# A change to a kernel

A Trainium2 kernel in raw Bass. Each change is traced through the code before it is run; then its result is given, and at the end why.

## The inputs

From the reference program:

~~~python
D_MODEL = 1024
BATCH = 1
SEQ = 256
DEPTH = 2
GRID_W = 64
CTX_LEN = 256
RET_HEADS = 4
RET_DK = 128
RET_DV = 256
RET_CHUNK = 128
RET_GAMMA_EXP0 = 5
NA_HEADS = 8
NA_DH = 64
NA_KH_MAX = 8
NA_KW = 16
FOU_GROUPS = 4
FOU_DG = 128
N_BRANCH = 3
D_FF = 2816
ROPE_BASE = 10000.0
LN_EPS = 1e-6
RET_QK_W = RET_HEADS * RET_DK
RET_V_W = RET_HEADS * RET_DV
NA_W = NA_HEADS * NA_DH
FOU_W = FOU_GROUPS * FOU_DG
SPLIT_SIZES = (RET_QK_W, RET_QK_W, RET_V_W, RET_V_W, NA_W, NA_W, NA_W, FOU_W, N_BRANCH * D_MODEL)
SPLIT_POINTS = tuple(sum(SPLIT_SIZES[:i + 1]) for i in range(len(SPLIT_SIZES) - 1))
D_IN = sum(SPLIT_SIZES)
DEEPNORM_ALPHA = (2 * DEPTH) ** 0.25
DEEPNORM_BETA = (8 * DEPTH) ** -0.25
kernel_name = 'hybrid_retention_natten_fnet_prefix_trunk'
~~~

The reference program's inputs, by name, type and shape:

~~~text
x: float32 [1, 256, 1024]
c: float32 [1, 1024]
ctx: float32 [1, 256, 1024]
c_ctx: float32 [1024]
ada_w: float32 [2, 1024, 9216]
ada_b: float32 [2, 9216]
ln_w: float32 [2, 3, 1024]
ln_b: float32 [2, 3, 1024]
ffa_w1: float32 [2, 1024, 2816]
ffa_w3: float32 [2, 1024, 2816]
ffa_w2: float32 [2, 2816, 1024]
mix_w_in: float32 [2, 1024, 8192]
ret_decay_logit: float32 [2, 2, 4]
ret_gn_w: float32 [2, 1024]
ret_gn_b: float32 [2, 1024]
ret_w_out: float32 [2, 1024, 1024]
na_rpb: float32 [2, 8, 15, 31]
na_w_out: float32 [2, 512, 1024]
fou_w_out: float32 [2, 512, 1024]
mix_w_o: float32 [2, 1024, 1024]
ffb_w1: float32 [2, 1024, 2816]
ffb_w3: float32 [2, 1024, 2816]
ffb_w2: float32 [2, 2816, 1024]
~~~

## The kernel

This version passes the check below. Parts that the changes do not touch are left out, as marked.

~~~python
import itertools
from contextlib import ExitStack
import concourse.bass as bass
from concourse import mybir
F32 = mybir.dt.float32
F32R = mybir.dt.float32r
ALU = mybir.AluOpType
ACT = mybir.ActivationFunctionType
AXX = mybir.AxisListType.X
P = 128
D = 1024
KD = D // P
SEQ = CTX = 256
TOK = SEQ + CTX
NT = TOK // P
LT = SEQ // P
DEPTH = 2
FF = 2816
KF = FF // P
GRID_W = 64
ROWS = SEQ // GRID_W
RH, DK, DV = 4, 128, 256
NH, DH = 8, 64
FG = 4
RPB_R, RPB_C = 15, 31
TAB = 128
EPS = 1e-6
ALPHA = float((2 * DEPTH) ** 0.25)
C_RQ, C_RK, C_RV, C_RG = 0, 512, 1024, 2048
C_NQ, C_NK, C_NV, C_FU, C_GT = 3072, 3584, 4096, 4608, 5120
RING = 4
TAIL = RING
UN = 1024
# ... lines 34 to 41 stand in the diff
        return [(p, 0, SEQ) for p in range(KF)]
# ... lines 43 to 52 stand in the diff
        nonlocal u
        at[name] = u
        u += n
    put("first", N_FIRST)
    for l in range(DEPTH):
        two = 2 if l < DEPTH - 1 else 1
        put(("w13", 3 * l), 2 * len(ffn_steps(3 * l)))
        put(("w2", 3 * l), 2 * KF)
        put(("ret_in", l), len(ret_steps(l)))
        put(("rv", l), 8)
        put(("fu", l), 4)
        put(("na_in", l), 2 * 4)
        put(("nv", l), 4)
# ... lines 66 to 71 left out
def trunk(nc, io, out):
    AT = plan()
    END = AT["end"]
    ctx = ExitStack()
    with ctx:
        def sem(name):
            return ctx.enter_context(nc.semaphore(name))
        def sb(name, shape, dt=F32, scope=ctx):
            return scope.enter_context(nc.sbuf_tensor(name, shape, dt))
        ps = ctx.enter_context(nc.psum_tensor("ps", [P, 8, 512], F32))
# ... lines 82 to 85 left out
        swap = sb("swap", [P, P])
        ropeC = sb("ropeC", [P, SEQ])
        ropeS = sb("ropeS", [P, SEQ])
# ... lines 89 to 120 left out
        with Scope() as s:
            rv = sb("rv", [P, NT, RH * DV], scope=s)
# ... lines 123 to 126 left out
        with Scope() as s:
            nkq = sb("nkq", [P, 2, 4, TOK], scope=s)
            nv = sb("nv", [P, NT, NH * DH], scope=s)
# ... lines 130 to 137 left out
        with Scope() as mix:
            rgz = sb("rgz", [P, KD, TOK], scope=mix)
            with Scope() as s:
                kq = sb("kq", [P, 8, TOK], scope=s)
# ... lines 142 to 145 left out
                rq2 = sb("rq2", [P, 2, SEQ], scope=s)
# ... lines 147 to 163 left out
        tab = nc.dram_tensor("rpb_table", [DEPTH, NH, RPB_R, TAB], F32).ap()
        loaded = [sem(f"loaded{i}") for i in range(RING)]
        w_rounded, w_split, unit_done = sem("w_rounded"), sem("w_split"), sem("unit_done")
# ... lines 167 to 171 left out
        ada_step, adab_turned, adab_copied, adab_ready = [sem(n) for n in ("ada_step", "adab_turned", "adab_copied", "adab_ready")]
        gbias_in, first_mm, ada_mm, gate_ready, mods_ready = [sem(n) for n in ("gbias_in", "first_mm", "ada_mm", "gate_ready", "mods_ready")]
        y_tile, ln_in, post_stat, post_rstd, x_ready = [sem(n) for n in ("y_tile", "ln_in", "post_stat", "post_rstd", "x_ready")]
# ... lines 175 to 178 left out
        in_copied, rv_copied, nv_copied = sem("in_copied"), sem("rv_copied"), sem("nv_copied")
        rg_sig, rg_silu = sem("rg_sig"), sem("rg_silu")
        rope_mm, rope_done = sem("rope_mm"), sem("rope_done")
        dec_arg, dec_exp, dec_ready = sem("dec_arg"), sem("dec_exp"), sem("dec_ready")
        rv_tile, nv_tile, r_score, r_prob, r_out, r_sq, r_var, r_vare, r_rstd, r_diag, r_spread, r_taken, r_used, r_fin = [
            sem(n) for n in ("rv_tile", "nv_tile", "r_score", "r_prob", "r_out", "r_sq", "r_var", "r_vare", "r_rstd", "r_diag", "r_spread", "r_taken", "r_used", "r_fin")]
# ... lines 185 to 190 left out
        g_sig, g_sum = sem("g_sig"), sem("g_sum")
        dve_step, pool_step = sem("dve_step"), sem("pool_step")
        stored = sem("stored")
        def tiles(i):
            return NT if i < SUBS - 2 else LT
        def htiles(i):
            return NT if i < SUBS - 1 else LT
        def post0(i):
            return sum(tiles(j) for j in range(i))
        def pre0(i):
            return sum(htiles(j) for j in range(i))
# ... lines 202 to 208 stand in the diff
        def in_banks(i):
            return [h_bank(i, t) + j for t in range(LT) for j in range(2)]
        def free_bank(i, n):
            return OUT_BANKS[i][n]
        def mid(l):
            return TOK if l < DEPTH - 1 else SEQ
        ffns = [i for i in range(SUBS) if i % 3 != 1]
        def ff0(i):
            return sum(len(ffn_steps(j)) for j in ffns if j < i)
        def half_step(i, p, half):
            if i == SUBS - 1 or p >= HEAD:
                return p
            return p if half == 0 else KF + p
        def stage0(i):
# ... lines 223 to 233 stand in the diff
        f_items = [[(gr, s) for gr in range(FG) for s in range(2 if l < DEPTH - 1 else 1)] for l in range(DEPTH)]
        r0 = [0, len(r_items[0])]
        n0 = [0, len(n_items[0])]
# ... lines 237 to 239 left out
        def streams(i):
            return 2 if tiles(i) == NT else 1
        def early(l):
            return 2 // (len(r_items[l]) // RH)
        def key_n(item):
            return TOK if item[1] == 0 else CTX
        def chunks(i):
            if i < 0:
                return [(0, 0)]
            return [(i, 2)] + ([(i + 1, 0), (i + 1, 1)] if i + 1 < SUBS else [])
# ... lines 250 to 260 left out
        def load_bias(queue, l, h):
            for r in range(ROWS):
                row = (l * NH + h) * RPB_R + 7 - r
                src = bass.AP(tab.tensor, offset=row * TAB, ap=[[1, GRID_W], [TAB, ROWS], [1, GRID_W]])
# ... lines 265 to 269 left out
        def _(sp):
            def unit(u, src):
                if u >= N_FIRST + RING:
                    sp.wait_ge(w_split, u - RING + 1)
                elif u >= RING:
                    sp.wait_ge(unit_done, u - RING + 1)
                s = u % RING
                k = src.shape[1]
                sp.dma_start(raw[:, s, :].rearrange("p (k n) -> p k n", k=k), src).then_inc(loaded[s], 16)
# ... lines 279 to 285 left out
            def gate_bias(i):
# ... lines 287 to 289 left out
                sp.dma_start(gbias[:], io["ada_b"][i // 3, c:c + D].partition_broadcast(P)).then_inc(gbias_in, 16)
# ... lines 291 to 297 left out
            def ln_params(i):
                if i % 3 == 1:
                    sp.wait_ge(unit_done, AT["wo", i // 3])
# ... lines 301 to 305 left out
            def ffn(i):
# ... lines 307 to 312 left out
                pace = FFN_ADA if i + 1 < SUBS else LAST_ADA
# ... lines 314 to 326 left out
            def mixer(l):
# ... lines 328 to 330 left out
                for n, (r, lo, hi) in enumerate(ret_steps(l)):
                    c0 = C_RG if r < KD else C_RK - KD * P if r < 12 else C_RQ - 12 * P
# ... lines 333 to 350 left out
                for h in range(2, NH):
                    sp.wait_ge(n_max, n0[l] + len(n_items[l]) // NH * (h - 1))
# ... lines 353 to 373 left out
            for t in range(LT):
                sp.wait_ge(x_ready, post0(SUBS - 1) + t + 1)
# ... lines 376 to 378 left out
        def _(act):
            A = nc.scalar
            def rounded(u):
# ... lines 382 to 385 left out
                act.wait_ge(unit_done, u - RING + 1)
                A.activation(wh[:, s, :], raw[:, s, :], ACT.Copy).then_inc(w_rounded, 1)
            def normalise(i, t):
                act.wait_ge(pre_rstd, pre0(i) + t + 1)
                if t >= LT:
                    act.wait_ge(h_lo, pre0(i) + t - LT + 1)
                A.activation(tB[:, t % 2], x[:, t], ACT.Identity, scale=mv[:, 1, t, 2:3],
                             bias=mv[:, 1, t, 3:4]).then_inc(pre_norm, 1)
            def modulate(i, t):
                act.wait_ge(mods_ready, 2 * (i + 1))
                act.wait_ge(h_turned, pre0(i) + t + 1)
                b = h_bank(i, t)
                y = ps[:, b:b + 2].rearrange("p a n -> p (a n)").rearrange("p (k n) -> p k n", k=KD)
                s = t // LT
                for k in range(KD):
                    ins = A.activation(tB[:, t % 2, k * P:(k + 1) * P], y[:, k], ACT.Identity, scale=modT[:, i % 2, 1, k, s:s + 1],
                                       bias=modT[:, i % 2, 0, k, s:s + 1])
                ins.then_inc(h_mod, 1)
                act.wait_ge(h_mod, pre0(i) + t + 1)
                A.activation(hh[:, :, t * P:(t + 1) * P], tB[:, t % 2].rearrange("p (k n) -> p k n", k=KD),
                             ACT.Copy).then_inc(h_hi, 1)
            def stage(i, u, src, n, q):
                sh_ = (stage_m if i % 3 == 1 else stage_f)[0]
                half, k0 = divmod(q, n)
                if q >= TAIL:
                    act.wait_ge(unit_done, u + q - TAIL + 1)
# ... lines 412 to 415 left out
                A.activation(sh_[:, q % TAIL], src[:, k0, half * SEQ:(half + 1) * SEQ], ACT.Copy).then_inc(stage_hi, 1)
# ... lines 417 to 429 left out
            def begin(i, u):
# ... lines 431 to 439 left out
                else:
                    for t in range(LT):
                        normalise(i, t)
                        for j in range(2):
                            rounded(u + 2 * t + j)
                modulate(i, 0)
                modulate(i, 1)
            def ffn(i):
                u, m = AT["w13", i], ff0(i)
                B, steps = in_banks(i), ffn_steps(i)
                for q, (p, lo, hi) in enumerate(steps):
                    v, j = u + 2 * q, q % 2
                    if i == 0:
                        if q == 0:
                            normalise(i, 2)
# ... lines 455 to 474 stand in the diff
                f, b = 2 * l * RH + h, (2 * l + 1) * RH + h
                act.wait_ge(dec_arg, RH * l + h + 1)
                if RH * l + h >= 1:
# ... lines 478 to 481 left out
            def retention(l):
# ... lines 483 to 486 left out
                for t in range(len(items)):
# ... lines 488 to 490 left out
                    A.activation(rq2[:], ps[:, 4 + t % 3].rearrange("p (a n) -> p a n", a=2), ACT.Square).then_inc(r_sq, 1)
# ... lines 492 to 516 left out
                        A.copy(ah[:, pr, 0:N], ps[:, 4 + pr % 2, 0:N]).then_inc(n_hi, 1)
            def mixer(l):
                i, N = 3 * l + 1, mid(l)
# ... lines 520 to 531 stand in the diff
                act.dma_start(dft_d[:], io["k_dft_d"]).then_inc(dft_in, 16)
                act.dma_start(dft_n[:], io["k_dft_n"]).then_inc(dft_in, 16)
                for p in range(4):
                    act.wait_ge(in_copied, 4 + in0[l] + max(n for n, (r, a, b) in enumerate(ret_steps(l)) if r // 2 == p) + 1)
# ... lines 536 to 541 left out
                u = AT["rv", l]
# ... lines 543 to 548 left out
                for t, (gr, s) in enumerate(f_items[l]):
                    act.wait_ge(f_two, f0[l] + t + 1)
                    A.copy(fh[:, gr, s * SEQ:(s + 1) * SEQ], ps[:, 6 + t % 2, 0:SEQ]).then_inc(f_hi, 1)
# ... lines 552 to 558 left out
                for t in range(NT):
                    act.wait_ge(*((nv_tile, (NT - 1) * l + t + 1) if t < NT - 1 else (unit_done, u + 4)))
                    A.copy(nv[:, t], ps[:, t]).then_inc(nv_copied, 1)
# ... lines 562 to 565 left out
                def gate(v, mm, w):
                    act.wait_ge(unit_done, v + 2 * w + 1)
                    act.wait_ge(g_sum, 40 * l + 5 * mm + 2 * w + 1)
                    A.activation(sg[:, w, 0:N], ps[:, (0, 2, 5)[w], 0:N], ACT.Sigmoid).then_inc(g_sig, 1)
                for mm in range(KD):
# ... lines 571 to 578 left out
                    if mm == KD - 1:
                        act.wait_ge(unit_done, v + 4)
# ... lines 581 to 584 left out
            act.sem_inc(g_sig, 3)
# ... lines 586 to 598 left out
            for dst, name in ((flip, "k_flip"), (swap, "k_swap"), (ropeC, "k_rope_c"), (ropeS, "k_rope_s"), (wmask, "k_wmask")):
                act.dma_start(dst[:], io[name]).then_inc(const_in, 16)
# ... lines 601 to 604 left out
            act.wait_ge(pad_in, 16 * DEPTH)
            for l in range(DEPTH):
                act.dma_start(tab[l].rearrange("h r c -> (h r) c"), pad[:, l, :]).then_inc(tab_in, 16)
            act.wait_ge(tab_in, 16 * DEPTH)
# ... lines 609 to 621 left out
        def _(pool):
# ... lines 623 to 628 left out
            def rstd(which, t, done):
# ... lines 630 to 637 left out
                G.tensor_scalar(m[:, 3:4], m[:, 3:4], -1.0, None, ALU.mult).then_inc(done, 1)
# ... lines 639 to 665 left out
        def _(dve):
# ... lines 667 to 701 left out
            def take_mods(s, w, bank, scale):
# ... lines 703 to 706 left out
                V.scalar_tensor_tensor(out=modT[:, s % 2, w, :, 0:ns], in0=y[:, :, 0:ns], scalar=scale, in1=b, op0=ALU.mult,
                                       op1=ALU.add).then_inc(mods_ready, 1)
            def turned_mods(i, w):
# ... lines 710 to 720 left out
                V.tensor_tensor(m, m, b, ALU.add).then_inc(mods_ready, 1)
            def next_mods(i, w, bank):
                dve.wait_ge(ada_mm, ada_sums(i + 1) - 1 + w)
                take_mods(i + 1, w, bank, float(DV))
            def stats(src, which, t, done):
                for k in range(2):
                    ins = V.bn_stats(st[:, which, t % 2, 6 * k:6 * k + 6], src[:, k * 512:(k + 1) * 512])
                link(ins)
                V.bn_aggr(mv[:, which, t, 0:2], st[:, which, t % 2, 0:12]).then_inc(done, 1)
            def residual(i, t):
# ... lines 731 to 742 stand in the diff
                link(V.scalar_tensor_tensor(out=a, in0=x[:, t], scalar=ALPHA, in1=a, op0=ALU.mult, op1=ALU.add))
                stats(a, 0, t, post_stat)
            def front(i, t):
                a = tA[:, t % 2]
                dve.wait_ge(post_rstd, post0(i - 1) + t + 1)
                link(V.scalar_tensor_tensor(out=a, in0=a, scalar=mv[:, 0, t, 0:1], in1=lnw[:], op0=ALU.subtract, op1=ALU.mult))
                V.scalar_tensor_tensor(out=x[:, t], in0=a, scalar=mv[:, 0, t, 2:3], in1=lnb[:], op0=ALU.mult,
                                       op1=ALU.add).then_inc(x_ready, 1)
                if i < SUBS and t < htiles(i):
                    dve.wait_ge(x_ready, post0(i - 1) + t + 1)
                    stats(x[:, t], 1, t, pre_stat)
            def rest(i, t):
                dve.wait_ge(h_hi, pre0(i) + t + 1)
                V.tensor_tensor(hl[:, :, t * P:(t + 1) * P], tB[:, t % 2].rearrange("p (k n) -> p k n", k=KD),
                                f(hh[:, :, t * P:(t + 1) * P]), ALU.subtract).then_inc(h_lo, 1)
            def first_norm():
                ada(-1, 0)
                dve.wait_ge(x_in, 16 * NT)
# ... lines 761 to 765 left out
                dve.wait_ge(adab_turned, DEPTH)
                V.tensor_copy(adaT[:].rearrange("p l r -> p (l r)"), ps[:, 6, 0:DEPTH * 72]).then_inc(adab_copied, 1)
                dve.wait_ge(adab_copied, 1)
                for l in range(DEPTH):
# ... lines 770 to 772 left out
                dve.wait_ge(unit_done, N_FIRST)
# ... lines 774 to 776 left out
                for j in range(RING):
                    split(N_FIRST + j)
                for t in range(LT):
# ... lines 780 to 785 stand in the diff
                        for t in range(LT):
                            rest(i, t)
                    return
                residual(i, 0)
                residual(i, 1)
                front(i, 0)
                front(i, 1)
                if i < SUBS:
                    for j in range(RING):
                        split(u + j)
                    for t in range(LT):
                        rest(i, t)
            def stage(i, src, n, q):
# ... lines 799 to 803 left out
            def down(i, u, src, n):
                for q in range(TAIL, n * (2 if both(i) else 1)):
                    split(u + q)
                    stage(i, src, n, q)
                    if both(i):
                        k0 = q - n
                        if k0 == 4:
                            residual(i + 1, 0)
                        if k0 == (6 if n == KF else 5):
                            residual(i + 1, 1)
                        if k0 == (8 if n == KF else 6):
                            front(i + 1, 0)
                        if k0 == (10 if n == KF else 7):
                            front(i + 1, 1)
                        if k0 == 16:
                            rest(i + 1, 0)
                        if k0 == 18:
                            rest(i + 1, 1)
            def ffn(i):
# ... lines 823 to 829 stand in the diff
                    if i == 0:
# ... lines 831 to 847 stand in the diff
                    V.tensor_tensor(g[:, p, lo:hi], sgb, ps[:, B[2 * j + 1], lo:hi], ALU.mult).then_inc(ff_mul, 1)
                    if q == gate_step:
                        for st in range(streams(i)):
                            b0 = free_bank(i, st)
                            take_gates(i, st, (b0, b0 + 1))
                    if i + 1 < SUBS and q in (17, 22):
                        turned_mods(i, (q - 17) // 5)
                    for _ in range(pace[q]):
                        ada(i, n)
# ... lines 857 to 866 stand in the diff
                ff_, bb = 2 * l * RH + h, (2 * l + 1) * RH + h
                d = dec[:, h % 2, 0:2]
                link(V.tensor_scalar(d, dist[:, 0], small[:, 5, ff_:ff_ + 1], None, ALU.mult))
                V.scalar_tensor_tensor(out=d, in0=dist[:, 1], scalar=small[:, 5, bb:bb + 1], in1=d, op0=ALU.mult,
# ... lines 871 to 875 left out
            def retention(l):
                items, b = r_items[l], r0[l]
                per = len(items) // RH
                def probs(t):
# ... lines 880 to 889 left out
                    V.scalar_tensor_tensor(out=rp[:, t % 2, 0:n], in0=y, scalar=float(DK ** -0.5), in1=dec[:, h % 2, 0:n],
                                           op0=ALU.mult, op1=ALU.mult).then_inc(r_prob, 1)
# ... lines 892 to 908 left out
                def finish(t):
# ... lines 910 to 915 left out
                    V.tensor_tensor(w, w, ro[:], ALU.mult).then_inc(r_fin, 1)
# ... lines 917 to 932 left out
            def attention(l, N):
                items, b = n_items[l], n0[l]
                per = len(items) // NH
                def invert(t):
# ... lines 937 to 940 left out
                    V.tensor_scalar(jd[:, t % 3], flip[:] if items[t][1] == 0 else ident[:], nmax[:, t % 3, 3:4], None,
                                    ALU.mult).then_inc(n_jd, 1)
                def maximum(t):
# ... lines 944 to 951 left out
                    V.tensor_scalar(nmax[:, t % 3, 1:2], nmax[:, t % 3, 0:1], -1.0, None, ALU.mult).then_inc(n_max, 1)
# ... lines 953 to 963 left out
            def copy_in(dst, u, idx):
                dve.wait_ge(unit_done, u + 1)
                V.tensor_copy(dst, ps[:, idx % 4, 0:dst.shape[-1]]).then_inc(in_copied, 1)
            def mixer(l):
# ... lines 968 to 994 stand in the diff
                    V.tensor_tensor(w, w, rp[:, p % 2].rearrange("p a n -> p (a n)").rearrange("p (a n) -> p a n", a=2)[:, :, 0:N],
                                    ALU.mult).then_inc(rg_silu, 1)
                decays(l)
                u = AT["rv", l]
                for k in range(KD - TAIL):
                    split(u + 4 + k)
                for t in range(NT):
                    if t < NT - 1:
                        dve.wait_ge(rv_tile, (NT - 1) * l + t + 1)
                    else:
                        dve.wait_ge(unit_done, u + KD)
# ... lines 1006 to 1008 left out
                    link(V.tensor_scalar(m, m, 1.0 / DV, None, ALU.mult))
# ... lines 1010 to 1015 left out
                for t in range(len(f_items[l]) + 1):
# ... lines 1017 to 1021 left out
                    if t >= 1:
                        gr, s = f_items[l][t - 1]
                        dve.wait_ge(f_hi, f0[l] + t)
                        V.tensor_tensor(fl[:, gr, s * SEQ:(s + 1) * SEQ], ps[:, 6 + (t - 1) % 2, 0:SEQ],
                                        f(fh[:, gr, s * SEQ:(s + 1) * SEQ]), ALU.subtract).then_inc(f_lo, 1)
# ... lines 1027 to 1031 left out
                for j in range(4):
                    split(u + 4 + j + 4)
                    dve.wait_ge(unit_done, u + 4 + j + 1)
# ... lines 1035 to 1039 left out
                    ins.then_inc(in_copied, 1)
# ... lines 1041 to 1052 left out
                for mm in range(KD):
                    v, q = u + 5 * mm, 5 + 40 * l + 5 * mm
                    z = rgz[:, mm, 0:N]
                    def gated(w, out, bank, uu):
                        dve.wait_ge(g_sig, 3 + 24 * l + 3 * mm + w + 1)
                        dve.wait_ge(unit_done, v + uu)
                        V.tensor_tensor(out, sg[:, w, 0:N], ps[:, bank, 0:N], ALU.mult).then_inc(g_sum, 1)
# ... lines 1060 to 1064 left out
                    for n, (w, bank) in enumerate(((1, 3), (2, 4))):
                        if n:
                            split(v + 8)
                            if mm == KD - 1:
                                for t in range(TAIL):
                                    stage(i, rgz, KD, t)
                        gated(w, sg[:, w, 0:N], bank, 4)
                        dve.wait_ge(g_sum, q + 2 + 2 * n)
                        V.tensor_tensor(z, z, sg[:, w, 0:N], ALU.add).then_inc(g_sum, 1)
                        dve.wait_ge(g_sum, q + 3 + 2 * n)
# ... lines 1075 to 1081 stand in the diff
                down(i, AT["wo", l], rgz, KD)
            dve.sem_inc(ff_mul, 2)
            dve.sem_inc(in_copied, 4)
# ... lines 1085 to 1087 left out
            V.tensor_tensor(c2[:], c2[:], c2s, ALU.mult).then_inc(c_silu, 1)
# ... lines 1089 to 1093 left out
            link(V.tensor_tensor(small[:, 2], small[:, 1], small[:, 3], ALU.mult))
            link(V.tensor_tensor(small[:, 3], small[:, 2], small[:, 2], ALU.mult))
            link(V.tensor_scalar(small[:, 4], small[:, 3], 1.0 / 15, None, ALU.mult))
# ... lines 1097 to 1112 left out
        def _(pe):
            T = nc.tensor
# ... lines 1115 to 1120 left out
            def form_a(u, bank, src, n, kts=KD, row=0, last=True, n0=0):
                s = u % RING
                if row == 0:
                    ready(u)
                for kt in range(kts):
                    c = (row + kt) * P
                    ins = three(ps[:, bank, n0:n], (wh[:, s, c:c + P], wl[:, s, c:c + P]),
                                (src[0][:, kt, n0:n], src[1][:, kt, n0:n]), kt == 0, kt == kts - 1)
                if last:
                    ins.then_inc(unit_done, 1)
            def first(u):
# ... lines 1132 to 1136 left out
                ins.then_inc(unit_done, 1)
            def ada_gates(i, st, banks):
                pe.wait_ge(ada_step, ada_ops[ada0(i) + KD])
                for h in range(2):
                    T.matmul(ps[:, banks[h], :], mean256[:], acc[:, st, h * 512:(h + 1) * 512], start=True, stop=True).then_inc(ada_mm, 1)
            def ada_mods(i, w, bank):
                pe.wait_ge(ada_step, ada_ops[ada0(i) + (w + (2 if i >= 0 else 1)) * KD])
                for k in range(KD):
                    for st in range(htiles(i + 1) // LT):
                        c = 2 * (w * KD + k) + st
                        ins = T.matmul(ps[:, bank, c:c + 1], acc[:, st, k * P:(k + 1) * P], mean256[:, 0:1], start=True, stop=True)
                ins.then_inc(ada_mm, 1)
# ... lines 1149 to 1154 left out
            def turn(i, t):
                b = h_bank(i, t)
                pe.wait_ge(pre_norm, pre0(i) + t + 1)
                for k in range(KD):
                    ins = T.transpose(ps[:, b + k // 4, (k % 4) * P:(k % 4 + 1) * P], tB[:, t % 2, k * P:(k + 1) * P], ident[:])
                ins.then_inc(h_turned, 1)
            def down(i, u, n):
                sh_, sl_ = stage_m if i % 3 == 1 else stage_f
                l = i // 3
                def product(q, t, first=False, last=False):
                    s, c = (u + q) % RING, t % LT * P
                    a = (sh_[:, q % TAIL, c:c + P], sl_[:, q % TAIL, c:c + P])
                    for h in range(2):
                        w = slice(h * 512, (h + 1) * 512)
                        ins = three(ps[:, OUT_BANKS[i][t] + h, :], a, (wh[:, s, w], wl[:, s, w]), first, last)
                    return ins
                def staged(q):
                    pe.wait_ge(w_split, u + q + 1)
# ... lines 1173 to 1200 stand in the diff
                        if k0 == 10:
                            turn(i + 1, 0)
                        if k0 == 12:
                            turn(i + 1, 1)
# ... lines 1205 to 1214 stand in the diff
                pe.wait_ge(h_lo, pre0(i) + LT)
                for q, (p, lo, hi) in enumerate(ffn_steps(i)):
                    v, j = u + 2 * q, q % 2
                    if hi == TOK and lo == 0:
# ... lines 1219 to 1226 stand in the diff
                            ada_gates(i, st, (b0, b0 + 1))
                    if i + 1 < SUBS and q == 17:
                        pe.wait_ge(gate_ready, gate_halves(i + 1))
                        ada_turns(i, 0)
                    if i + 1 < SUBS and q == 22:
                        pe.wait_ge(mods_ready, 2 * i + 3)
                        ada_turns(i, 1)
                    form_a(v + 1, B[2 * j + 1], src, hi, n0=lo)
                pe.wait_ge(gate_ready, gate_halves(i + 1))
# ... lines 1236 to 1242 stand in the diff
                    for kk in range(kt_per):
                        kt = k * kt_per + kk
                        a = (hh[:, kt, t * P:(t + 1) * P], hl[:, kt, t * P:(t + 1) * P])
                        for h in range(width_ // 512):
                            w = slice(kk * 512 + h * 512, kk * 512 + (h + 1) * 512)
                            ins = three(ps[:, t * (width_ // 512) + h, :], a, (wh[:, s, w], wl[:, s, w]),
                                        kt == 0, kt == KD - 1)
# ... lines 1250 to 1259 stand in the diff
                        ins = product(k, t)
                        if t == NT - 1:
                            ins.then_inc(unit_done, 1)
                        elif k == n - 1:
                            ins.then_inc(tile_done, 1)
                    if t in between:
                        between[t]()
            def retention(l):
                items, b = r_items[l], r0[l]
                def scores(t):
# ... lines 1270 to 1272 left out
                    for j, kt in enumerate(range(NT) if s == 0 else range(LT, NT)):
                        ins = T.matmul(ps[:, 2 * (t % 2) + j // 2, (j % 2) * SEQ:(j % 2 + 1) * SEQ],
# ... lines 1275 to 1302 left out
                pe.wait_ge(rv_copied, NT * l + 1)
                scores(0)
                pe.wait_ge(rv_copied, NT * (l + 1))
                for t in range(len(items) + 2):
# ... lines 1307 to 1314 left out
                    if t == len(items):
                        pe.wait_ge(r_prob, b + t)
                        pe.wait_ge(in_copied, in0[l] + 1 + RET[l])
                        form_a(AT["fu", l], 0, (hh, hl), mid(l))
            def attention(l):
                items, b = n_items[l], n0[l]
                per = len(items) // NH
                def scores(t):
# ... lines 1323 to 1327 left out
                    T.matmul(ps[:, SCORE_BANKS[t % 3], 0:key_n(items[t])], nkq[p0:p0 + DH, 1, h // 2, c:c + P],
                             nkq[p0:p0 + DH, 0, h // 2, s * SEQ:TOK], start=True, stop=True).then_inc(n_score, 1)
# ... lines 1330 to 1337 left out
                def values(t):
# ... lines 1339 to 1345 left out
                    for j, kt in enumerate(kts):
                        ins = T.matmul(ps[p0:p0 + DH, 4 + pr % 2, c:c + P], nv[:, kt, h * DH:(h + 1) * DH],
# ... lines 1348 to 1356 left out
            def mixer(l):
                i, N, src = 3 * l + 1, mid(l), (hh, hl)
                c0 = in0[l] + 1
                def inputs(u, idx, n):
# ... lines 1361 to 1398 stand in the diff
                            pe.wait_ge(dft_in, 32 * (l + 1))
                        for a in range(2):
                            c = s * SEQ + a * P
                            ins = T.matmul(ps[:, 4 + t % 2, a * SEQ:(a + 1) * SEQ], fu[:, gr, c:c + P], dft_d[:], start=True, stop=True)
                        ins.then_inc(f_one, 1)
                    if t >= 1:
# ... lines 1405 to 1408 left out
                        for a in range(2):
                            for part in range(2):
                                ins = T.matmul(ps[:, 6 + v % 2, 0:SEQ], fA[:, v % 2, a, part * P:(part + 1) * P],
# ... lines 1412 to 1422 stand in the diff
                attention(l)
                u = AT["merge", l]
                for mm in range(KD):
# ... lines 1426 to 1441 stand in the diff
                    form_a(v + 3, 3, (ah, al), N, kts=4, last=False)
# ... lines 1443 to 1449 stand in the diff
                first(u)
            pe.wait_ge(ident_in, 16)
            pe.wait_ge(adab_in, 16 * DEPTH)
            for l in range(DEPTH):
                T.transpose(ps[:, 6, l * 72:(l + 1) * 72], adarow[:, l, :], ident[0:72, 0:72]).then_inc(adab_turned, 1)
            for u in range(RING, N_FIRST):
                first(u)
            turn(0, 0)
            turn(0, 1)
            ada_mods(-1, 0, 1)
            pe.wait_ge(mods_ready, 2)
            pe.wait_ge(adab_copied, 1)
            for l in range(DEPTH):
# ... lines 1463 to 1465 left out
def constants():
# ... lines 1467 to 1474 left out
    swap = np.zeros((P, P), f32)
    C, S = np.zeros((P, SEQ), f32), np.zeros((P, SEQ), f32)
# ... lines 1477 to 1495 left out
    both = np.stack([np.cos(ang) * s, -np.sin(ang) * s], 1).astype(f32)
# ... lines 1497 to 1510 left out
def kernel(**inputs):
# ... lines 1512 to 1516 left out
    both = [("na_fou_w_out", np.concatenate([inputs["na_w_out"], inputs["fou_w_out"]], axis=1))]
# ... lines 1518 to 1525 left out
~~~

## The check

Each version is built for the chip and then run in the instruction-level simulator with its race detector on. The run must end, and the outputs must be finite and agree with the reference within bounds. A version can fail by a data race, a semaphore race, a deadlock, NaN or inf, wrong values, a read of memory that it has not written, or a refusal by the build. The simulator fills memory that was never written with NaN and refuses most reads of bytes that still belong to an earlier tile.

## Change 1, to the kernel above

~~~diff
--- before.py
+++ after.py
@@ -34,8 +34,8 @@
 SUBS = 3 * DEPTH
 AR = 2
 HEAD = 7
-FFN_ADA = (0,) * HEAD + (2, 1, 2, 1, 2) * 3 + (0,) * HEAD
-LAST_ADA = (2, 1, 2, 1, 2) + (0,) * (KF - 5)
+FFN_ADA = (0,) * HEAD + (2, 2, 2, 2, 0) * 3 + (0,) * HEAD
+LAST_ADA = (1,) * KD + (0,) * (KF - KD)
 N_FIRST = KD
 def ffn_steps(i):
     if i == SUBS - 1:
@@ -43,10 +43,16 @@
     return ([(p, 0, SEQ) for p in range(HEAD)] + [(p, 0, TOK) for p in range(HEAD, KF)] +
             [(p, SEQ, TOK) for p in range(HEAD)])
 def ret_steps(l):
-    first = [(r, 0, SEQ) for r in (*range(KD), *range(12, 16))] + [(r, 0, TOK) for r in range(8, 12)]
-    if l == DEPTH - 1:
-        return first
-    return first + [(r, SEQ, TOK) for r in (*range(KD), *range(12, 16))]
+    first = [(r, 0, SEQ) for r in (*range(KD), *range(12, 16), *range(8, 12))]
+    return first + [(r, SEQ, TOK) for r in ((*range(KD), *range(12, 16)) if l < DEPTH - 1 else ())] + [(r, SEQ, TOK) for r in range(8, 12)]
+def ret_slots(l):
+    out, j = [], 0
+    for n, (r, lo, hi) in enumerate(ret_steps(l)):
+        out.append(("unit", n, r, lo, hi))
+        if KD + 2 <= n < KD + 10:
+            out.append(("rope", j, ret_steps(l)[n - 2][0] - KD))
+            j += 1
+    return out
 def plan():
     at, u = {}, 0
     def put(name, n):
@@ -202,7 +208,7 @@
         def both(i):
             return tiles(i) == NT
         def y_tiles(i):
-            return sum(not both(j) for j in range(i))
+            return i
         OUT_BANKS = ((6, 0, 2, 4), (6, 0, 2, 4), (2, 4, 6, 0), (6, 0, 2, 4), (6, 0), (2, 4))
         def h_bank(i, t):
             return OUT_BANKS[i - 1][t] if i else (2, 4, 6, 0)[t]
@@ -223,11 +229,7 @@
             return sum((KF if j % 3 != 1 else KD) * (2 if both(j) else 1) for j in range(i))
         RET = [len(ret_steps(l)) for l in range(DEPTH)]
         in0 = [0, RET[0] + 12]
-        rope_rows = [[(n, r - KD) for n, (r, a, b) in enumerate(ret_steps(l)) if r >= KD and a == 0] for l in range(DEPTH)]
-        X_UNITS = 12
-        def rope_at(l, n):
-            late = [max(m + 1, X_UNITS) for m, k in rope_rows[l]]
-            return [j for j in range(8) if late[j] == n]
+        X_UNITS = 16
         r_items = [[(h, s) for h in range(RH) for s in range(2 if l < DEPTH - 1 else 1)] for l in range(DEPTH)]
         n_items = [[(h, s, q) for h in range(NH) for s in range(2 if l < DEPTH - 1 else 1) for q in range(LT)]
                    for l in range(DEPTH)]
@@ -455,20 +457,16 @@
                             normalise(i, 3)
                         if q in (1, 2):
                             modulate(i, q + 1)
-                    elif htiles(i) == NT:
-                        if q == 4:
-                            normalise(i, 2)
-                        if q == 5:
-                            normalise(i, 3)
-                            modulate(i, 2)
-                        if q == 6:
-                            modulate(i, 3)
+                    elif htiles(i) == NT and q in (3, 5):
+                        normalise(i, 2 + q // 4)
                     if q >= len(steps) - TAIL:
                         stage(i, AT["w2", i], g, KF, q - (len(steps) - TAIL))
                     rounded(v + 4)
                     act.wait_ge(unit_done, v + 1)
                     act.wait_ge(ff_mul, m + q + 1)
                     A.activation(sgf[:, j, lo:hi], ps[:, B[2 * j], lo:hi], ACT.Sigmoid).then_inc(ff_sig, 1)
+                    if i and htiles(i) == NT and q in (3, 5):
+                        modulate(i, 2 + q // 4)
                     rounded(v + 5)
                 down(i, AT["w2", i], g, KF)
             def decay(l, h):
@@ -520,12 +518,13 @@
                 u = AT["ret_in", l]
                 for j in range(RET[l]):
                     rounded(u + 4 + j)
+                    if j == 6:
+                        normalise(i, 2)
                     if j == 7:
-                        normalise(i, 2)
-                    if j == 9:
+                        modulate(i, 2)
+                    if j == 8:
                         normalise(i, 3)
-                        modulate(i, 2)
-                    if j == 11:
+                    if j == 12:
                         modulate(i, 3)
                 act.wait_ge(h_lo, pre0(i + 1))
                 act.dma_start(dist[:], io["k_dist"]).then_inc(dist_in, 16)
@@ -731,12 +730,10 @@
                 k, a, b = i - 1, tA[:, t % 2], OUT_BANKS[i - 1][t]
                 u, n = (AT["wo", k // 3], KD) if k % 3 == 1 else (AT["w2", k], KF)
                 dve.wait_ge(ln_in, 32 * i)
-                if both(k):
-                    dve.wait_ge(unit_done, u + n * (1 + t // LT))
-                elif t == 0:
+                if t == (LT if both(k) else 0):
                     dve.wait_ge(y_tile, y_tiles(k) + 1)
                 else:
-                    dve.wait_ge(unit_done, u + n)
+                    dve.wait_ge(unit_done, u + n * (1 + t // LT))
                 dve.wait_ge(gate_ready, gate_halves(i))
                 link(V.scalar_tensor_tensor(out=a, in0=ps[:, b:b + 2].rearrange("p a n -> p (a n)"),
                                             scalar=1.0 if k % 3 == 1 else 0.5, in1=gateB[:, t // LT], op0=ALU.mult, op1=ALU.mult))
@@ -780,6 +777,7 @@
                     rest(0, t)
             def begin(i, u):
                 if both(i - 1):
+                    residual(i, 2)
                     for j in range(RING):
                         split(u + j)
                     if i % 3 == 2:
@@ -823,7 +821,7 @@
                 u, m = AT["w13", i], ff0(i)
                 B, steps = in_banks(i), ffn_steps(i)
                 n_ada, n = KD * len(chunks(i)), 0
-                pace, gate_step = (FFN_ADA, 12) if i + 1 < SUBS else (LAST_ADA, 5)
+                pace, gate_step = (FFN_ADA, 12) if i + 1 < SUBS else (LAST_ADA, 9)
                 for q, (p, lo, hi) in enumerate(steps):
                     v, j = u + 2 * q, q % 2
                     sgb = sgf[:, j, lo:hi]
@@ -831,17 +829,19 @@
                         if q in (4, 5):
                             rest(i, q - 2)
                     elif htiles(i) == NT:
-                        if q in (0, 1):
-                            residual(i, q + 2)
-                        if q in (2, 3):
-                            front(i, q)
-                        if q in (6, 7):
-                            rest(i, q - 4)
+                        if q == 0:
+                            residual(i, 3)
+                        if q in (1, 3):
+                            front(i, 2 + q // 2)
+                        if q == 4:
+                            rest(i, 2)
                     if q >= len(steps) - TAIL:
                         stage(i, g, KF, q - (len(steps) - TAIL))
                     split(v + 4)
                     dve.wait_ge(ff_sig, m + q + 1)
                     V.tensor_tensor(sgb, sgb, ps[:, B[2 * j], lo:hi], ALU.mult).then_inc(ff_gate, 1)
+                    if i and htiles(i) == NT and q == 6:
+                        rest(i, 3)
                     split(v + 5)
                     dve.wait_ge(ff_gate, m + q + 1)
                     dve.wait_ge(unit_done, v + 2)
@@ -857,10 +857,10 @@
                         n += 1
                 assert n == n_ada
                 down(i, AT["w2", i], g, KF)
-            def rope(l, j):
-                t = kq[:, rope_rows[l][j][1], 0:SEQ]
+            def rope(l, j, k, bank):
+                t = kq[:, k, 0:SEQ]
                 dve.wait_ge(rope_mm, 8 * l + j + 1)
-                V.tensor_tensor(rq2[:, j % 2], ps[:, 4 + j % 2, 0:SEQ], ropeS[:], ALU.mult)
+                V.tensor_tensor(rq2[:, j % 2], ps[:, bank, 0:SEQ], ropeS[:], ALU.mult)
                 link(V.tensor_tensor(t, t, ropeC[:], ALU.mult))
                 V.tensor_tensor(t, t, rq2[:, j % 2], ALU.add).then_inc(rope_done, 1)
             def dec_first(l, h):
@@ -968,27 +968,26 @@
                 i, N = 3 * l + 1, mid(l)
                 u = AT["ret_in", l]
                 B = in_banks(i)
-                for n, (r, lo, hi) in enumerate(ret_steps(l)):
+                for n, slot in enumerate(ret_slots(l)):
+                    bank = B[n % 4]
+                    if slot[0] == "rope":
+                        rope(l, slot[1], slot[2], bank)
+                        continue
+                    _, n, r, lo, hi = slot
                     if n == 0:
-                        residual(i, 2)
+                        residual(i, 3)
                     if n == 2:
-                        residual(i, 3)
-                    if n == 4:
                         front(i, 2)
-                    if n == 6:
+                    if n == 5:
                         front(i, 3)
-                    if n == 11:
+                    if n == 10:
                         rest(i, 2)
-                    if n == 12:
+                    if n == 14:
                         rest(i, 3)
                     split(u + n + 4)
                     dst = rgz[:, r, lo:hi] if r < KD else kq[:, r - KD, lo:hi]
                     dve.wait_ge(unit_done, u + n + 1)
-                    V.tensor_copy(dst, ps[:, B[n % 4], lo:hi]).then_inc(in_copied, 1)
-                    for j in rope_at(l, n):
-                        rope(l, j)
-                for j in rope_at(l, RET[l]):
-                    rope(l, j)
+                    V.tensor_copy(dst, ps[:, bank, lo:hi]).then_inc(in_copied, 1)
                 for p in range(4):
                     dve.wait_ge(rg_sig, 4 * l + p + 1)
                     w = rgz[:, 2 * p:2 * p + 2, 0:N]
@@ -1075,7 +1074,7 @@
                     if mm == 3:
                         next_mods(i, 0, 6)
                     if mm == 7:
-                        next_mods(i, 1, 7)
+                        next_mods(i, 1, 2)
                     else:
                         for n in range(2):
                             ada(i, MERGE_ADA + 2 * mm + n)
@@ -1173,28 +1172,15 @@
                     pe.wait_ge(stage_lo, stage0(i) + q + 1)
                 if i % 3 == 1:
                     pe.wait_ge(g_sum, 5 + 40 * l + 5 * (KD - 1) + 1)
-                if not both(i):
-                    for q in range(n - TAIL):
-                        staged(q)
-                        for t in range(LT):
-                            ins = product(q, t, first=q == 0)
-                        ins.then_inc(unit_done, 1)
-                    for t in range(LT):
-                        for q in range(n - TAIL, n):
-                            if t == 0:
-                                staged(q)
-                            ins = product(q, t, last=q == n - 1)
-                            if t:
-                                ins.then_inc(unit_done, 1)
-                            elif q == n - 1:
-                                ins.then_inc(y_tile, 1)
-                    return
-                for q in range(2 * n):
+                    pe.wait_ge(mods_ready, 2 * (i + 1) + 1)
+                total = 2 * n if both(i) else n
+                for q in range(total - TAIL):
                     half, k0 = divmod(q, n)
                     staged(q)
                     if q == n:
                         if i % 3 == 1:
                             pe.wait_ge(g_sum, 5 + 40 * (l + 1))
+                            pe.wait_ge(mods_ready, 2 * (i + 2))
                         else:
                             pe.wait_ge(ff_mul, 2 + ff0(i) + len(ffn_steps(i)))
                     if n == KF and half:
@@ -1205,10 +1191,20 @@
                     for t in range(LT * half, LT * half + LT):
                         ins = product(q, t, first=k0 == 0, last=k0 == n - 1)
                     ins.then_inc(unit_done, 1)
+                t0 = LT if both(i) else 0
+                for t in range(t0, t0 + LT):
+                    for q in range(total - TAIL, total):
+                        if t == t0:
+                            staged(q)
+                        ins = product(q, t, last=q == total - 1)
+                        if t > t0:
+                            ins.then_inc(unit_done, 1)
+                        elif q == total - 1:
+                            ins.then_inc(y_tile, 1)
             def ffn(i):
                 u, m = AT["w13", i], ff0(i)
                 B, src = in_banks(i), (hh, hl)
-                gate_step = 12 if i + 1 < SUBS else 5
+                gate_step = 12 if i + 1 < SUBS else 9
                 if i % 3 == 2:
                     turn(i, 0)
                     turn(i, 1)
@@ -1219,8 +1215,8 @@
                         pe.wait_ge(h_lo, pre0(i + 1))
                     pe.wait_ge(ff_mul, m + q + 1)
                     form_a(v, B[2 * j], src, hi, n0=lo)
-                    if htiles(i) == NT and q in ((1, 2) if i == 0 else (4, 5)):
-                        turn(i, q + 1 if i == 0 else q - 2)
+                    if htiles(i) == NT and q in ((1, 2) if i == 0 else (3, 5)):
+                        turn(i, q + 1 if i == 0 else 2 + q // 4)
                     if q == gate_step:
                         for st in range(streams(i)):
                             b0 = free_bank(i, st)
@@ -1236,7 +1232,7 @@
                 if i + 1 < SUBS:
                     pe.wait_ge(mods_ready, 2 * (i + 2))
                 down(i, AT["w2", i], KF)
-            def token_form(u, n, width_, tile_done, between={}):
+            def token_form(u, n, width_, tile_done, order, banks_free, between={}):
                 kt_per = UN // width_
                 def product(k, t):
                     s = (u + k) % RING
@@ -1250,10 +1246,14 @@
                     return ins
                 for k in range(n - TAIL):
                     ready(u + k)
-                    for t in range(NT):
+                    for t in order:
+                        if k == 0:
+                            banks_free(t)
                         ins = product(k, t)
                     ins.then_inc(unit_done, 1)
                 for t in range(NT):
+                    if n == TAIL:
+                        banks_free(t)
                     for k in range(n - TAIL, n):
                         if t == 0:
                             ready(u + k)
@@ -1361,38 +1361,45 @@
                     for j in range(4):
                         pe.wait_ge(in_copied, c0 + idx + j)
                         form_a(u + j, j, src, n)
-                def rope(j):
-                    m, k = rope_rows[l][j]
-                    pe.wait_ge(in_copied, c0 + 3 + m + 1)
-                    if j >= 2:
-                        pe.wait_ge(rope_done, 8 * l + j - 1)
-                    T.matmul(ps[:, 4 + j % 2, 0:SEQ], swap[:], kq[:, k, 0:SEQ], start=True, stop=True).then_inc(rope_mm, 1)
                 u = AT["ret_in", l]
-                B = in_banks(i)
+                B, slots = in_banks(i), ret_slots(l)
                 pe.wait_ge(h_lo, pre0(i) + LT)
-                for n, (r, lo, hi) in enumerate(ret_steps(l)):
+                for m, slot in enumerate(slots):
+                    if m >= 4:
+                        before = slots[m - 4]
+                        if before[0] == "unit":
+                            pe.wait_ge(in_copied, c0 + 3 + before[1] + 1)
+                        else:
+                            pe.wait_ge(rope_done, 8 * l + before[1] + 1)
+                    if slot[0] == "rope":
+                        _, j, k = slot
+                        pe.wait_ge(in_copied, c0 + 3 + KD + j + 1)
+                        T.matmul(ps[:, B[m % 4], 0:SEQ], swap[:], kq[:, k, 0:SEQ], start=True, stop=True).then_inc(rope_mm, 1)
+                        continue
+                    _, n, r, lo, hi = slot
                     if n == X_UNITS:
                         pe.wait_ge(h_lo, pre0(i + 1))
-                    pe.wait_ge(in_copied, c0 + n)
-                    form_a(u + n, B[n % 4], src, hi, n0=lo)
-                    if n in (8, 10):
-                        turn(i, n // 2 - 2)
-                    for j in rope_at(l, n):
-                        rope(j)
-                for j in rope_at(l, RET[l]):
-                    rope(j)
-                pe.wait_ge(in_copied, c0 + 3 + RET[l])
-                pe.wait_ge(rope_done, 8 * (l + 1))
-                token_form(AT["rv", l], KD, D, rv_tile)
+                    form_a(u + n, B[m % 4], src, hi, n0=lo)
+                    if n == 7:
+                        turn(i, 2)
+                    if n == 11:
+                        turn(i, 3)
+                def rv_banks(t):
+                    if t in (0, 3):
+                        pe.wait_ge(in_copied, c0 + 3 + RET[l])
+                        pe.wait_ge(rope_done, 8 * (l + 1))
+                def nv_banks(t):
+                    pe.wait_ge(in_copied, c0 + 3 + RET[l] + 8 + t + 1)
+                token_form(AT["rv", l], KD, D, rv_tile, (1, 2, 0, 3), rv_banks)
                 retention(l)
                 for j in range(1, 4):
                     pe.wait_ge(in_copied, c0 + RET[l] + j)
                     form_a(AT["fu", l] + j, j, src, N)
-                pe.wait_ge(in_copied, c0 + 3 + RET[l] + 4)
                 pe.wait_ge(r_fin, r0[l] + len(r_items[l]))
                 for t in range(len(f_items[l]) + 1):
                     if t < len(f_items[l]):
                         gr, s = f_items[l][t]
+                        pe.wait_ge(in_copied, c0 + 3 + RET[l] + gr + 1)
                         if t >= 2:
                             pe.wait_ge(f_onec, f0[l] + t - 1)
                         else:
@@ -1412,11 +1419,11 @@
                                                dft_n[:, a, part, :], start=a + part == 0, stop=a + part == 2)
                         ins.then_inc(f_two, 1)
                 u = AT["na_in", l]
+                pe.wait_ge(in_copied, c0 + 3 + RET[l] + 4)
                 inputs(u, RET[l] + 4, TOK)
                 inputs(u + 4, RET[l] + 8, N)
-                pe.wait_ge(in_copied, c0 + 3 + RET[l] + 12)
                 pe.wait_ge(f_lo, f0[l] + len(f_items[l]))
-                token_form(AT["nv", l], 4, 512, nv_tile,
+                token_form(AT["nv", l], 4, 512, nv_tile, range(NT), nv_banks,
                            {1 + st: lambda st=st: ada_gates(i, st, (6 - 2 * st, 7 - 2 * st)) for st in range(streams(i))})
                 pe.wait_ge(nv_copied, NT * (l + 1))
                 pe.wait_ge(gate_ready, gate_halves(i + 1))
@@ -1426,16 +1433,14 @@
                     v, sgn, smn = u + 5 * mm, 24 * l + 3 * mm, 40 * l + 5 * mm
                     pe.wait_ge(g_sig, sgn + 1)
                     form_a(v, 0, src, N)
-                    if mm == 3:
-                        ada_mods(i, 0, 6)
-                    if mm == 7:
-                        ada_mods(i, 1, 7)
                     pe.wait_ge(g_sum, smn + 1)
                     if mm == 0:
                         pe.wait_ge(o_lo, 2 * (l + 1))
                     form_a(v + 1, 1, (oh, ol), N)
                     pe.wait_ge(g_sig, sgn + 2)
                     form_a(v + 2, 2, src, N)
+                    if mm == 3:
+                        ada_mods(i, 0, 6)
                     pe.wait_ge(g_sum, smn + 4)
                     if mm == 0:
                         pe.wait_ge(n_lo, 4 * (l + 1))
@@ -1443,7 +1448,7 @@
                     form_a(v + 3, 4, (fh, fl), N, kts=4, row=4)
                     pe.wait_ge(g_sig, sgn + 3)
                     form_a(v + 4, 5, src, N)
-                pe.wait_ge(mods_ready, 2 * (i + 2))
+                ada_mods(i, 1, 2)
                 down(i, AT["wo", l], KD)
             pe.wait_ge(c_silu, 1)
             for u in range(RING):
~~~

### Trace

1. Hunks in order.
- `FFN_ADA`, `LAST_ADA`: pacing of the ada chunks.
- `ret_steps` puts q and k rows last of the first pass; new `ret_slots` interleaves ropes into the unit bank rotation.
- `y_tiles(i)` returns i; `rope_rows`/`rope_at` go; `X_UNITS` is 16.
- ScalarE ffn and mixer: `normalise`/`modulate` move (tB, hh).
- `residual`: second-half tile 2 waits on `y_tile`. `begin`: new `residual(i, 2)`.
- VectorE ffn: residual/front/rest move; gate step 9 in the last ffn.
- VectorE rope and mixer: rope reads a rotating bank; `next_mods(i, 1, 2)` instead of bank 7.
- TensorE `down`: one tail for all sublayers; waits on `mods_ready`.
- TensorE ffn turns at q 3 and 5; `token_form` gains `order` and `banks_free`.
- TensorE mixer: slots, `rv_banks`, `nv_banks`, later fu waits; `ada_mods(i, 0, 6)` moves after `form_a(v + 2, ...)`; `ada_mods(i, 1, 2)` follows the merge loop.

2. Pacing. `FFN_ADA` has 7 + 15 + 7 = 29 entries, as many as the steps, and sums to 24. Eight are issued by q=10, sixteen by q=15, 24 by q=20, ahead of steps 12, 17 and 22. `LAST_ADA` has 22 entries, sum 8, ended at q=7 before step 9. The assert `n == n_ada` holds.

3. `ret_steps`/`ret_slots`. For l=0 there are 16 + 12 + 4 = 32 steps, for l=1 20. Ropes follow units 10..17, with rows from steps 8..15, that is k = 4..7, 0..3: all eight. Rope j waits `c0 + 3 + KD + j + 1`, the copy of step 8+j. The later SEQ:TOK copies touch other columns of kq.

4. Bank rotation. B is [6, 7, 0, 1] in both mixers. Slot m waits for slot m-4: a unit by `in_copied` at in0+4+n+1, a rope by `rope_done`. VectorE walks the same list and takes `bank` before n is rebound, so both sides name the same bank. No cycle appears: TensorE's unit 14 needs a split made at VectorE unit 10, where `rest(i, 2)` waits on `h_hi` from ScalarE j=7, whose turn is behind unit 7.

5. Tile 3 in the mixer: `normalise(i, 3)` at j=8 needs `front(i, 3)` at n=5; turn(3) is behind unit 11; modulate at j=12; `rest(i, 3)` at n=14; TensorE asks `h_lo` at n=16. Each wait looks backwards. For the ffn: front 2 at q=1, normalise and turn at 3, rest at 4; front 3 at 3, turn at 5, rest at q=6, and `h_lo` is wanted at q=7. Closed.

6. `down`. Each sublayer gives one `y_tile`, so `y_tiles(k) + 1` is k+1. With both halves, tile 2 finishes its four tail units, then tile 3 posts `unit_done` for each: total u+2n, which residual(3) awaits. Residual(2) reads tile 2's banks while TensorE writes tile 3's, different banks.

7. `token_form`. For rv, order (1, 2, 0, 3) writes banks 2..5 first; those held tiles 2 and 3, freed by the `h_lo` wait at unit 16. Banks 0, 1, 6, 7 wait on `in_copied` and `rope_done`. For nv, n equals TAIL, so `nv_banks(t)` is called in the second loop, with the copy that read bank t. The fu wait per `gr` names the right copy, and the full wait stands before `inputs`.

8. `ada_mods(i, 0, 6)` after the third unit: bank 6 is not in the merge's 0..5, and `down` waits `mods_ready` 2(i+1)+1 before tile 0 overwrites it. Bank 2 of `ada_mods(i, 1, 2)` is protected from the later tile 2 by `mods_ready` 2(i+2) at q==n.

9. What of the access before it? Bank 2 is also the merge's second gate: `form_a(v + 2, 2, src, N)`, read on ScalarE by `A.activation(sg[:, w, 0:N], ps[:, (0, 2, 5)[w], 0:N], ACT.Sigmoid)` with w=1. In l=0, mm=7, that read starts once `unit_done` reaches v+3.

10. Can TensorE reach `ada_mods(i, 1, 2)` earlier than that read ends? After `form_a(v + 2, ...)` its printed waits are `g_sum` smn+4, `g_sig` sgn+3, readiness of units v+3 and v+4, and `ada_step`. `act.sem_inc(g_sig, 3)` offsets the counter: gate w of mm=7 yields 3 + 21 + w + 1, so w=1 yields 26. The wait is 21 + 3 = 24, the third gate of mm=6. The `g_sum` offset is 5 likewise (`q = 5 + 40 * l + 5 * mm`), so 35 + 4 = 39 is mm=6's fourth step. The regular reuse of bank 2 carries `pe.wait_ge(g_sig, sgn + 2)`; after the last trip nothing asks for g_sig 26.

11. Does `ada_step` order it? The merge calls `ada(i, MERGE_ADA + 2 * mm + n)` only for mm other than 7, so the last is issued at the end of VectorE's mm=6, behind mm=6's gates only. The mm=7 sigmoid is not behind it.

12. Do unit waits? Unit v+3 is split by mm=6's `split(v + 8)`. Unit v+4 is rounded once unit v frees its slot; where that rounding stands against gate 1 on ScalarE is in left-out lines. It needs only unit v, whereas gate 1 needs unit v+2, so an order through it is not shown. `next_mods(i, 1, 2)` and the `mods_ready` waits come after the write.

13. So the matmul writes into bank 2 and ScalarE's mm=7 read of it have no printed ordering edge. The Trainium skill's PSUM page says two engines on one bank and quadrant at once is a collision error even at differing columns; here columns 0.. are overlapped too. The old bank 7 had no such reader.

14. Weighing. The reordered retention, turns, tails and pacing close. The remaining fault is the write into bank 2 after the merge loop, first met in layer 0. It is a missing order rather than a blocked wait, so the forecast is a data race on PSUM; the only escape is an ordering hidden in ScalarE's unseen rounding sequence.

Verdict before the run: it fails with a data race (chance of passing: 24 in 100).

### Result

The version failed with a data race.

~~~text
PsumBankConflict: PSUM bank conflict (core 0): PE WRITE(ps) and the earlier Activation READ(ps) both use PSUM bank 2, partitions 0-31, and nothing orders them: the earlier instruction is Activation instruction #517 and engine PE is only synchronized with Activation instructions through #513.
Prior Instruction I-2903 : ACT Activation wait:S[g_sum]>=38 out=[dt.float32@sg_set+512:[[1536, 128], [1, 512]]] in=[dt.float32@ps_set+1024:[[4096, 128], [1, 512]], 0, 1, 0] func=ActivationFunctionType.Sigmoid  update:S[g_sig]++1
Current Instruction I-15533 :  PE Matmult wait:S[ada_step]>=112 out=[dt.float32@ps_set+1040:[[4096, 128], [1, 1]]] in=[dt.float32@mean256_set:[[128, 128], [1, 1]], dt.float32@acc_set:[[2048, 128], [1, 128]]] start_tensor_calc=True stop_tensor_calc=True tile_size=(128, 128) tile_position=(0, 0) 
~~~

## Trying a fix

Steps 9 and 10 found this. `g_sum` >= 38 marks the mm=7, w=1 sigmoid of layer 0, reading bank 2 (offset 1024). `ada_step` >= 112, offset 1040 is column 16 of `ada_mods(i, 1, 2)`. TensorE is synchronized through Activation #513, short of #517.

~~~diff
--- before.py
+++ after.py
@@ -1449,4 +1449,5 @@
                     pe.wait_ge(g_sig, sgn + 3)
                     form_a(v + 4, 5, src, N)
+                pe.wait_ge(g_sig, 24 * (l + 1) + 2)
                 ada_mods(i, 1, 2)
                 down(i, AT["wo", l], KD)
~~~

The wait continues the loop's `sgn + 2` rule to mm=8: 26 in layer 0 and 50 in layer 1, exactly the last bank 2 sigmoid. That sigmoid needs only unit v+2 and mm=6's `g_sum` step, both behind TensorE's new wait, so no cycle appears. VectorE reads banks 1, 3 and 4 in the merge. The main risk is a fault hidden in the tails or in layer 1, which the run had not reached. Chance of passing: 85 in 100.

The patched version passed the check.

The pass confirms the added `g_sig` wait; the patched version was not run on a chip. It cures the fault, giving up only overlap of the last bank 2 gate with `ada_mods`. The two needs of that sigmoid stand ahead of TensorE's new wait, not behind it: unit v+2 is issued earlier, and TensorE has already waited for `g_sum` 39. "VectorE reads banks 1, 3 and 4" omits `next_mods` on 6 and 2; its bank 1 read, and "needs only", rest on left-out lines. The tails "had not reached" is false of the first ffn's tail: it precedes this mixer.

## Why change 1 failed

The deciding rule is the Trainium skill's, on its PSUM page: accesses by two engines to one bank and quadrant must be ordered, reads included. Before the change the second `ada_mods` wrote bank 7, which the merge's gates do not use, and inside the merge loop bank 2 was rewritten only behind `pe.wait_ge(g_sig, sgn + 2)`. By that page an overlap on a chip raises `PSUM_COLLISION` and can corrupt the read; whether timing would let it overlap is not run.

The trace in hindsight. The forecast was right, and for the real cause. Steps 9 to 11 decided it.

Step 13 is false in "columns 0.. are overlapped too": with w=1, `c = 2 * (w * KD + k) + st` runs from 16 to 31. The overlap stands, since the read takes all 512 columns. Step 9's "starts once `unit_done` reaches v+3" leaves out the `g_sum` wait in front of the same sigmoid.

Step 12 left open, on left-out lines, whether the rounding orders the pair; the result settles that it does not. The patched version passed with one wait added, so no second fault in the change failed the check.

To carry over. When a PSUM write is moved to a bank that a loop uses and placed after the loop, check that the last trip's reader on another engine is ordered before the write, by a wait or a chain of waits; the wait that guards reuse inside the loop belongs to the next trip and never runs after the last one.
